# A change to a kernel

A Trainium2 kernel in raw Bass. Each change is traced through the code before it is run; then its result is given, and at the end why.

## The inputs

From the reference program:

~~~python
D_MODEL = 1024
BATCH = 1
SEQ = 256
DEPTH = 2
HEAD_DIM = 64
ROPE_THETA = 10000.0
NORM_EPS = 1e-6
NEG = -1e30
BRANCH_W = D_MODEL // 2
N_BRANCH = 4
NSA_HEADS = BRANCH_W // HEAD_DIM
NSA_KV = 2
NSA_R = NSA_HEADS // NSA_KV
CMP_LEN = 32
CMP_STRIDE = 16
CMP_HIDDEN = 256
SEL_LEN = 64
SEL_TOPK = 16
NSA_WINDOW = 512
SEL_Q_CHUNK = 32
FORCE_BONUS = 1e3
SWA_HEADS = BRANCH_W // HEAD_DIM
SWA_KV = 2
SWA_R = SWA_HEADS // SWA_KV
SWA_WINDOW = 128
Q_BLOCK = 128
CONV_CH = BRANCH_W
CONV_WIDTH = 31
POOL_CH = BRANCH_W
POOL_WINDOWS = (2, 4, 8, 16)
POOL_GROUPS = 4
POOL_GROUP_CH = POOL_CH // POOL_GROUPS
D_FF = ((8 * D_MODEL // 3) + 127) // 128 * 128
FFN_CONV_WIDTH = 3
IN_SIZES = (
    NSA_HEADS * HEAD_DIM,
    3 * 2 * NSA_KV * HEAD_DIM,
    3 * NSA_HEADS,
    SWA_HEADS * HEAD_DIM,
    2 * SWA_KV * HEAD_DIM,
    2 * CONV_CH,
    POOL_CH,
)
IN_COLS = sum(IN_SIZES)
DEPTH_2 = 1
CTX_LEN = 256
GRID_W = 64
SSD_HEADS = 16
SSD_HEAD_DIM = 64
SSD_GROUPS = 2
OFF_Z = 0
def setup_inputs(seed=0):
    out = dict(first_inputs(seed))
    for name, value in second_inputs(seed + 1).items():
        if name != "x":
            out[name + "_2"] = value
    return out
def setup_inputs(seed=0):
    import zlib
    import numpy as np
    out = dict(_drawn_inputs(seed))
    spreads = {}
    factors = {'swa_sinks': 4.641,
     'conv_b': 4.104,
     'conv_ln_b': 8.0,
     'ffn_conv_b': 4.75,
     'ctx_2': 8.0,
     'c_ctx_2': 7.734,
     'b_mod_2': 7.028,
     'conv_b_2': 8.0,
     'a_log_2': 3.998,
     'd_skip_2': 64.0,
     'ssd_norm_g_2': 28.351,
     'q_norm_g_2': 8.0,
     'k_norm_g_2': 8.0,
     'ln1_b_2': 2.768,
     'b_rg_2': 37.259,
     'b_re_2': 64.0,
     'ln2_b_2': 2.76}
    for name, (base, spread) in spreads.items():
        noise = np.random.default_rng([zlib.crc32(name.encode()), seed]).standard_normal(out[name].shape)
        drawn = base * np.exp(spread * noise) if base else spread * noise
        out[name] = jnp.asarray(drawn.astype(out[name].dtype))
    for name, factor in factors.items():
        out[name] = (out[name] * factor).astype(out[name].dtype)
    return out
~~~

## The kernel

This version passes the check below. Parts that the changes do not touch are left out, as marked.

~~~python
from contextlib import ExitStack
import numpy as np
import concourse.bass as bass
import concourse.mybir as mybir
F32 = mybir.dt.float32
F32R = mybir.dt.float32r
ALU = mybir.AluOpType
ACT = mybir.ActivationFunctionType
AX_X = mybir.AxisListType.X
P = 128
T = 256
TT = T // P
D = 1024
KD = D // P
# ... lines 15 to 18 left out
EPS = 1e-6
# ... lines 20 to 23 left out
TAPS = 31
# ... lines 25 to 84 left out
class Jobs:
    def __init__(self, psum, filled, drained, region=REGION, ring=4):
        self.psum, self.filled, self.drained, self.region, self.ring = psum, filled, drained, region, ring
        self.jobs, self.turn, self.sum, self.next = {}, {}, {}, 0
    def plan(self, name, region=None, drains=1):
        if region is None:
            region, self.next = f"a{self.next % self.ring}", self.next + 1
        before, turn = self.sum.get(region, 0), self.turn.get(region, 0)
        self.jobs[name] = (region, turn + 1, before, before + drains)
        self.turn[region], self.sum[region] = turn + 1, before + drains
    def out(self, name):
        at, width = self.region[self.jobs[name][0]]
        return self.psum[:, at:at + width]
    def claim(self, pe, name):
        region, _, before, _ = self.jobs[name]
# ... lines 100 to 103 left out
    def wait_filled(self, eng, name):
        region, turn, _, _ = self.jobs[name]
        eng.wait_ge(self.filled[region], turn)
    def drain(self, ins, name):
        ins.then_inc(self.drained[self.jobs[name][0]], 1)
    def wait_drained(self, eng, name):
        region, _, _, after = self.jobs[name]
        eng.wait_ge(self.drained[region], after)
class Signal:
    def __init__(self, sem):
        self.sem, self.n = sem, 0
    def up(self, ins):
        self.n += 1
        ins.then_inc(self.sem, 1)
    def here(self, eng, less=0):
        if self.n - less > 0:
            eng.wait_ge(self.sem, self.n - less)
# ... lines 121 to 136 left out
FIRST_C, FIRST_BA, FIRST_BG, FIRST_GATE, FIRST_UP, FIRST_WO, FIRST_FFN, FIRST_DOWN = 8, 10, 12, 14, 30, 38, 42, 64
# ... lines 138 to 140 left out
def plan_layer(jobs):
# ... lines 142 to 164 left out
    jobs.before_rounds = {r: jobs.sum.get(r, 0) for r in ("a2", "a3")}
# ... lines 166 to 174 left out
        if i == 0:
            jobs.plan("kc", "a0", drains=3)
    for i in range(2):
# ... lines 178 to 195 stand in the diff
    for c in range(2):
        for t in range(TT):
            jobs.plan(("wo", c, t), ("s0", "s1", "t", "u")[2 * t + c])
# ... lines 199 to 203 left out
    for i, r in zip(range(3, MOD_STEPS), ("s0", "s1", "t")):
        jobs.plan(("mod", i), r)
        jobs.plan(("modT", i), r)
# ... lines 207 to 213 stand in the diff
    drained = {r: sems(f"drained_{r}") for r in REGION}
    jobs = Jobs(psum, filled, drained)
    plan_layer(jobs)
# ... lines 217 to 224 left out
    conv_done = sems("conv_done")
    stat_ready = sems("stat_ready")
    lnstd_ready = sems("lnstd_ready")
# ... lines 228 to 230 left out
    cmp_p = sems("cmp_p")
# ... lines 232 to 237 left out
    ob_hi, ob_lo = sems("ob_hi"), sems("ob_lo")
# ... lines 239 to 263 left out
    ln_tm = pt_flat[:, 0:1024].rearrange("p (t c) -> p t c", t=2)
# ... lines 265 to 273 left out
    mixT, bglu, cpad, acc, tmp, mixS = (mem[k] for k in ("mixT", "bglu", "cpad", "acc", "tmp", "mixS"))
    brS = {n: mem["brS"][:, :, i, :, :] for i, n in enumerate((0, 2, 3))}
    brS[1] = mem["br1"]
    cols, rows, const = mem["cols"], mem["rows"], mem["const"]
    def K(name, a=0, b=None):
        at, width = CONST[name]
        return const[:, at + a:at + (width if b is None else b)]
# ... lines 281 to 294 left out
    stats, mv, lnstd = small[:, 104:116].rearrange("p (t s) -> p t s", t=2), small[:, 116:120].rearrange("p (t s) -> p t s", t=2), small[:, 120:122]
# ... lines 296 to 299 left out
    msq = small[:, 184:188]
    csc = mem["csc"]
# ... lines 302 to 315 left out
    def split_hi(act, n):
        before = user_before(n)
        if before is not None:
            c = SPLIT_CHUNKS[before[1]]
            act.wait_ge(used[c % SLOTS], before[0] * (N_LAYER_CHUNKS // SLOTS) + (c // SLOTS + 1))
        c = SPLIT_CHUNKS[n]
        act.wait_ge(landed[c % SLOTS], (l * (N_LAYER_CHUNKS // SLOTS) + (c // SLOTS + 1)) * 16)
        act.activation(hi_of(n), ring[:, c % SLOTS, :], ACT.Copy).then_inc(hi_ready, 1)
    def split_lo(eng, n):
        assert eng is nc.vector or n in POOL_LOWS
        half = slice(0, CH) if n not in POOL_LOWS else slice(CH // 2, CH) if eng is nc.vector else slice(0, CH // 2)
        eng.wait_ge(hi_ready, n + 1)
        eng.tensor_tensor(low_of(n)[:, half], ring[:, SPLIT_CHUNKS[n] % SLOTS, half], hi_of(n)[:, half].bitcast(F32), ALU.subtract)\
           .then_inc(lo_dve if eng is nc.vector else lo_pool, 1)
# ... lines 330 to 345 left out
    def tensor_program(pe):
# ... lines 347 to 352 left out
        def done_with(ins):
            ins.then_inc(used[(state["chunk"] - 1) % SLOTS], 1)
# ... lines 355 to 361 left out
        def transpose4(name, blocks):
            jobs.claim(pe, name)
            out = jobs.out(name)
            for i, b in enumerate(blocks):
                n = b.shape[1]
                mm = pe.transpose(out[0:n, i * P:(i + 1) * P], b, ident)
                if i == 0 and len(blocks) > 1:
                    carry(mm)
            jobs.fill(mm, name)
        def mod_half(i, half):
# ... lines 372 to 374 left out
            chunk = next_chunk().rearrange("p (k n) -> p k n", k=4)
# ... lines 376 to 435 left out
        for part in range(2):
# ... lines 437 to 465 left out
        def hid_half(kv, half):
            chunk = next_chunk().rearrange("p (l h) -> p l h", l=8)
# ... lines 468 to 487 left out
        for kv in range(2):
            for half in range(2):
                hid_half(kv, half)
                if (kv, half) == (1, 1):
# ... lines 492 to 494 left out
                    for t in range(TT):
                        mm = pe.matmul(jobs.out("gaT")[:, 24 * t:24 * t + 24], gaT[:, t * P:(t + 1) * P], K("sel", 0, 24), start=True, stop=True)
# ... lines 497 to 538 left out
        def gate_chunks(n):
            for _ in range(n):
                i = gate_at["n"]
                if i < 16:
                    if i == PAD_GATE:
                        next_chunk()
                        pe.sem_inc(used[(state["chunk"] - 1) % SLOTS], 1)
                    release(blocks_fm(("gate", i)))
                    gate_at["n"] += 1
                    if i in MOD_AFTER_GATE:
                        mod_half(*MOD_AFTER_GATE[i])
# ... lines 550 to 558 stand in the diff
            jobs.wait_drained(pe, ("rkT", t))
            jobs.wait_drained(pe, (("rqT", "rdT")[rq], t))
            for g in range(2):
                jobs.claim(pe, ("S", r, g))
# ... lines 563 to 581 left out
        def values(r):
            a, t = ROUNDS[r]
            v = ATT[a][3]
            name = ("O", max(a, 1), t)
            if a != 1:
# ... lines 587 to 593 stand in the diff
            for g in range(2):
                jobs.wait_drained(pe, ("PT", r, g))
            for kb in range(t + 1):
# ... lines 597 to 604 left out
        for r in range(len(ROUNDS) + 1):
# ... lines 606 to 615 left out
            gate_chunks(1)
            if r == 0:
                cmp_scores()
# ... lines 619 to 633 stand in the diff
                        pe.wait_ge(ob_lo, TT)
                    for name in {0: [("O", 1, 0), ("O", 1, 1)], 3: [("O", 2, 0), ("O", 2, 1)], 2: [("pool", 0), ("pool", 1)],
# ... lines 636 to 641 stand in the diff
                        out, fs = jobs.out(name)[:, b * T:(b + 1) * T], slice((2 * i + b) * P, (2 * i + b + 1) * P)
                        for k in range(4):
                            mm = pe.matmul(out, hi[:, k, fs], brS[n][:, 0, k, :], start=(k == 0), stop=False)
                            if k == 0:
                                carry(mm)
                            pe.matmul(out, hi[:, k, fs], brS[n][:, 1, k, :], start=False, stop=False)
                            mm = pe.matmul(out, lo[:, k, fs], brS[n][:, 0, k, :], start=False, stop=(k == 3))
                    jobs.fill(mm, name)
                release(name)
        for c in range(2):
            for half in range(2):
                hi, lo = (part.rearrange("p (k n) -> p k n", k=4) for part in next_split())
# ... lines 654 to 673 left out
        for j in range(FB):
            hi, lo = (part.rearrange("p (k m) -> p k m", k=KD) for part in next_split())
# ... lines 676 to 693 left out
        for i in range(FB // 2):
            hi, lo = (part.rearrange("p (q n) -> p q n", q=BLOCKS) for part in next_split())
# ... lines 696 to 718 left out
    def scalar_program(act, next_heads):
        order = Signal(a_order)
# ... lines 721 to 739 left out
        def copy_out(name, dst, src=None, scale=1.0, func=ACT.Copy):
            jobs.wait_filled(act, name)
            jobs.drain(act.activation(dst, jobs.out(name) if src is None else src, func, scale=scale), name)
# ... lines 743 to 766 left out
        for t in range(TT):
            copy_out(("qT", t), qTs[:, 0, :, t * P:(t + 1) * P], jobs.out(("qT", t)).rearrange("p (m t) -> p m t", m=4), 0.125)
        split_hi(act, FIRST_BA + 1)
        def ba_out(i):
            copy_out(("ba", i), bglu[:, 2 * i:2 * i + 2, TAPS - 1:TAPS - 1 + T], jobs.out(("ba", i)).rearrange("p (b t) -> p b t", b=2))
        ba_out(0)
        copy_out(("hid", 0), hsum[:, 0, :], jobs.out(("hid", 0))[:, 0:T])
# ... lines 774 to 776 left out
        copy_out(("bg", 0), sg[:, 0, :], func=ACT.Sigmoid)
        copy_out(("hid", 1), hsum[:, 1, :], jobs.out(("hid", 1))[:, 0:T])
        split_hi(act, FIRST_GATE)
        copy_out("gaT", small[:, 0:48], jobs.out("gaT")[:, 0:48], func=ACT.Sigmoid)
        copy_out(("bg", 1), sg[:, 1, :], func=ACT.Sigmoid)
        for t in range(TT):
            copy_out(("rqT", t), qTs[:, 1, :, t * P:(t + 1) * P], jobs.out(("rqT", t)).rearrange("p (m t) -> p m t", m=4), 0.125)
            copy_out(("rdT", t), qTs[:, 2, :, t * P:(t + 1) * P], jobs.out(("rdT", t)).rearrange("p (m t) -> p m t", m=4), 0.125)
        split_hi(act, FIRST_GATE + 1)
        for kv in range(2):
            for ht in range(2):
# ... lines 788 to 792 left out
                copy_out(("hidT", kv), dst, src, func=ACT.Gelu_apprx_tanh)
        gate_at = {"n": 0}
        def gate_out(n):
            for _ in range(n):
                i = gate_at["n"]
                if i < 16:
                    n = BRANCH_ORDER[i // 4]
                    copy_out(("gate", i), gate_of[n][:, i % 4 * 512:(i % 4 + 1) * 512], func=ACT.Sigmoid if n == BRANCH_ORDER[-1] and i > 13 else ACT.Copy)
# ... lines 801 to 812 left out
        def cmp_exps():
            for t in range(TT):
                act.wait_ge(cmp_s, t + 1)
                act.activation(csc[:, t, :], csc[:, t, :], ACT.Exp).then_inc(cmp_e, 1)
        def pool_out():
            for i in range(2):
                jobs.wait_filled(act, ("pool", i))
                for b in range(2):
                    n = 2 * i + b
                    jobs.drain(act.activation(brS[2][:, 0, n, :], jobs.out(("pool", i))[:, b * T:(b + 1) * T], ACT.Copy,
                                              scale=C("pool_s", n, n + 1)), ("pool", i))
        def out_copy(r):
            a, t = ROUNDS[r]
            if a > 0:
                copy_out(("O", a, t), brS[(0, 0, 3)[a]][:, 0, :, t * P:(t + 1) * P], jobs.out(("O", a, t)).rearrange("p (m t) -> p m t", m=4))
        def turned_out(r, g):
# ... lines 829 to 836 stand in the diff
                mod_out(MOD_AFTER_GATE[done][0])
# ... lines 838 to 856 stand in the diff
            g = gate_of[n][:, 0:blocks * 512]
            for i in range(blocks):
                jobs.wait_drained(act, ("gate", 4 * BRANCH_ORDER.index(n) + i))
# ... lines 860 to 862 left out
        gate_out(1)
        gate_hi()
        open_gates(BRANCH_ORDER[2])
# ... lines 866 to 875 stand in the diff
                                          scale=C("ln_g", b, b + 1), bias=C("ln_b", b, b + 1)), ("obT", t))
            jobs.wait_drained(act, ("obT", t))
# ... lines 878 to 884 stand in the diff
            act.activation(mixS[:, 0, 2 * i:2 * i + 2, :], mixT[:, 2 * i:2 * i + 2, :], ACT.Copy).then_inc(mix_hi, 1)
        mix_high(0)
        mix_high(1)
        split_hi(act, FIRST_WO + 1)
# ... lines 889 to 896 left out
        for c in range(2):
            for n in range(FIRST_WO + 2 + 2 * c, FIRST_WO + 4 + 2 * c):
# ... lines 899 to 937 left out
    def vector_program(dve, next_heads):
        order = Signal(v_order)
        conv = Signal(conv_done)
# ... lines 941 to 952 left out
        def low_parts(kind, turn, dst):
            for t in range(TT):
                for c in range(2):
                    dve.wait_ge(h_hi, 4 * turn + 2 * t + c + 1)
                    part = dst[:, :, 4 * c:4 * c + 4, t * P:(t + 1) * P]
                    jobs.drain(dve.tensor_tensor(part[:, 1, :, :], jobs.out((kind, t, c)).rearrange("p (m t) -> p m t", m=4),
                                                 part[:, 0, :, :].bitcast(F32), ALU.subtract), (kind, t, c))
        def mod_in(i):
# ... lines 961 to 963 left out
            jobs.drain(dve.tensor_tensor(mem["modT"][:, bass.ds(at, 4), :], jobs.out(name)[:, 0:8].rearrange("p (b v) -> p b v", v=2),
# ... lines 965 to 1014 left out
        for t in range(TT):
            jobs.wait_filled(dve, ("rkT", t))
            jobs.drain(dve.tensor_copy(rkT[:, :, t * P:(t + 1) * P], jobs.out(("rkT", t))[:, 0:384].rearrange("p (m t) -> p m t", m=3)), ("rkT", t))
        split_lo(dve, FIRST_BA + 1)
        jobs.wait_drained(dve, ("c", 1))
        for g in range(4):
# ... lines 1021 to 1037 left out
            dve.tensor_tensor(out[:, 0:16], out[:, 0:16], cpad[:, g, 16:32], ALU.subtract).then_inc(pooled, 1)
# ... lines 1039 to 1046 left out
        def conv_steps(n):
            for _ in range(n):
                i = conv_at["n"]
                if i >= 4 * TAPS:
                    return
                k, b = divmod(i, 4)
                w = C("conv_w", TAPS * b + k, TAPS * b + k + 1)
                if k == 0:
                    conv.up(dve.tensor_scalar(acc[:, b, :], bglu[:, b, 0:T], w, C("conv_b", b, b + 1), ALU.mult, ALU.add))
                else:
                    conv.here(dve, less=3)
                    conv.up(dve.scalar_tensor_tensor(out=acc[:, b, :], in0=bglu[:, b, k:k + T], scalar=w, in1=acc[:, b, :],
                                                     op0=ALU.mult, op1=ALU.add))
                conv_at["n"] += 1
        def cmp_blocks():
            jobs.wait_filled(dve, "kc")
            for g in range(2):
                jobs.drain(dve.tensor_copy(kblk[64 * g:64 * g + 64, 16 * g:16 * g + CMP_N], jobs.out("kc")[64 * g:64 * g + 64, 0:CMP_N]), "kc")
            jobs.drain(dve.tensor_tensor(vblk[:, :].rearrange("p (h d) -> p h d", h=8), bc(jobs.out("kc")[:, DH:2 * DH].unsqueeze(1), [P, 8, DH]),
                                         bc(K("blk8").unsqueeze(2), [P, 8, DH]), ALU.mult), "kc")
        def pool_low():
            for i in range(2):
                region, _, before, _ = jobs.jobs[("pool", i)]
                dve.wait_ge(drained[region], before + 2)
                for b in range(2):
                    n = 2 * i + b
                    jobs.drain(dve.scalar_tensor_tensor(out=brS[2][:, 1, n, :], in0=jobs.out(("pool", i))[:, b * T:(b + 1) * T],
                                                        scalar=C("pool_s", n, n + 1), in1=brS[2][:, 0, n, :].bitcast(F32),
                                                        op0=ALU.mult, op1=ALU.subtract), ("pool", i))
        def cmp_mask():
            for t in range(TT):
                jobs.wait_filled(dve, ("cs", t))
                s3 = csc[:, t, :].rearrange("p (h n) -> p h n", h=8)
                jobs.drain(dve.tensor_tensor(s3, jobs.out(("cs", t))[:, 0:P].rearrange("p (h n) -> p h n", h=8),
                                             bc(K("cmp_mask", 16 * t, 16 * t + 16).unsqueeze(1), [P, 8, 16]), ALU.add), ("cs", t))
                jobs.wait_drained(dve, ("cs", t))
                order.up(dve.tensor_reduce(cmax[:, t, :], s3, AX_X, ALU.max))
                order.here(dve)
                dve.tensor_tensor(s3, s3, bc(cmax[:, t, :].unsqueeze(2), [P, 8, 16]), ALU.subtract).then_inc(cmp_s, 1)
        def mask(r, g):
# ... lines 1087 to 1091 left out
            m = K("band" if a == 2 else "full_causal", 2 * P - nk, 2 * P)
            s3 = sc_of(r, g)[:, :, 0:nk]
            jobs.drain(dve.tensor_tensor(s3, jobs.out(name).rearrange("p (j k) -> p j k", j=4)[:, :, 0:nk],
# ... lines 1095 to 1103 left out
            order.here(dve)
            order.up(dve.tensor_tensor(nm, nm, sink, ALU.max))
            order.here(dve)
            order.up(dve.tensor_tensor(sinkv[:, g, :], sink, nm, ALU.subtract))
            order.here(dve)
            dve.tensor_scalar(nm, nm, -1.0, None, ALU.mult).then_inc(masked, 1)
        sinks_seen = Signal(tail_sent)
        def weigh(r, g):
# ... lines 1112 to 1114 left out
            if a == 2:
                sinks_seen.n += 1
                sinks_seen.here(dve)
                order.up(dve.tensor_tensor(d, d, sinkv[:, g, :], ALU.add))
                order.here(dve)
            order.up(dve.reciprocal(c, d))
            order.here(dve)
            if a < 2:
                order.up(dve.tensor_tensor(c, c, ga[:, t, 1 + a, :].rearrange("p (j g) -> p j g", g=2)[:, :, g], ALU.mult))
                order.here(dve)
# ... lines 1125 to 1127 left out
        def cmp_weigh():
            for t in range(TT):
                dve.wait_ge(cmp_e, t + 1)
                order.up(dve.tensor_reduce(cden[:, t, :], csc[:, t, :].rearrange("p (h n) -> p h n", h=8), AX_X, ALU.add))
                order.here(dve)
                order.up(dve.reciprocal(ccoef[:, t, :], cden[:, t, :]))
                order.here(dve)
                order.up(dve.scalar_tensor_tensor(out=ccoef[:, t, :], in0=ccoef[:, t, :], scalar=K("cmp_valid", t, t + 1),
                                                  in1=ga[:, t, 0, :], op0=ALU.mult, op1=ALU.mult))
                order.here(dve)
                s3 = csc[:, t, :].rearrange("p (h n) -> p h n", h=8)
                dve.tensor_tensor(s3, s3, bc(ccoef[:, t, :].unsqueeze(2), [P, 8, 16]), ALU.mult).then_inc(cmp_p, 1)
        def out_low(r):
            a, t = ROUNDS[r]
            if a > 0:
                region, _, before, _ = jobs.jobs[("O", a, t)]
                part = brS[(0, 0, 3)[a]][:, :, :, t * P:(t + 1) * P]
                dve.wait_ge(drained[region], before + 1)
                jobs.drain(dve.tensor_tensor(part[:, 1, :, :], jobs.out(("O", a, t)).rearrange("p (m t) -> p m t", m=4),
                                             part[:, 0, :, :].bitcast(F32), ALU.subtract), ("O", a, t))
        for r in range(len(ROUNDS) + 1):
            if r < len(ROUNDS):
                mask(r, 0)
# ... lines 1151 to 1158 stand in the diff
                cmp_blocks()
            if r == 1:
                cmp_weigh()
            if r >= 2:
                out_low(r - 2)
            if r < len(ROUNDS):
                weigh(r, 0)
                weigh(r, 1)
# ... lines 1167 to 1187 stand in the diff
                              ALU.subtract).then_inc(mix_lo, 1)
        k = 0
        for bi, n in enumerate(BRANCH_ORDER):
            dve.wait_ge(gates_ready, bi + 1)
            for i in range(4):
# ... lines 1193 to 1199 left out
                else:
                    if k >= 2:
                        dve.wait_ge(mixed, k - 1)
# ... lines 1203 to 1218 stand in the diff
        mix_low(2)
        mix_low(3)
        split_lo(dve, FIRST_WO + 1)
        def post_gain(kind, c, t):
# ... lines 1223 to 1225 left out
            jobs.drain(dve.tensor_tensor(tm[:, t, cs], jobs.out(name), R["post_mix" if kind == "wo" else "post_ffn"][:, cs], ALU.mult), name)
# ... lines 1227 to 1235 left out
        for c in range(2):
            for n in range(FIRST_WO + 2 + 2 * c, FIRST_WO + 4 + 2 * c):
# ... lines 1238 to 1246 left out
        for j in range(FB):
            u = hq[j % 2][:, (j // 2 % 2) * 512:(j // 2 % 2) * 512 + 512]
            out = jobs.out(("ffn", j))
            for step in (1, 2):
                for b in range(2):
# ... lines 1252 to 1255 left out
                    else:
                        order.here(dve, less=1)
                    ins = dve.scalar_tensor_tensor(out=u[:, b * T + step:(b + 1) * T], in0=out[:, b * T:(b + 1) * T - step], scalar=w,
                                                   in1=u[:, b * T + step:(b + 1) * T], op0=ALU.mult, op1=ALU.add)
                    if step == 2 and b == 1:
                        jobs.drain(ins, ("ffn", j))
# ... lines 1262 to 1275 left out
    def gpsimd_program(pool):
        order = Signal(g_order)
        def chain(ins):
            order.up(ins)
            order.here(pool)
        def pre_roots(turn):
            for t in range(TT):
                pool.wait_ge(squares, 2 * turn + t + 1)
                chain(pool.tensor_scalar(msq[:, t:t + 1], ss[:, t:t + 1], 1.0 / D, EPS, ALU.mult, ALU.add))
                pool.tensor_tensor(rstd[:, t:t + 1], msq[:, t:t + 1], K("mhalf", 0, 1), ALU.pow).then_inc(rstd_ready, 1)
                pool.wait_ge(rstd_ready, 4 * turn + t + 1)
        def post_roots(turn):
            for t in range(TT):
                pool.wait_ge(post_sq, 4 * turn + 3 + t)
                chain(pool.tensor_tensor(msq[:, t:t + 1], ss4[:, t, 0:1], ss4[:, t, 1:2], ALU.add))
                chain(pool.tensor_scalar(msq[:, t:t + 1], msq[:, t:t + 1], 1.0 / D, EPS, ALU.mult, ALU.add))
                pool.tensor_tensor(rstd[:, 2 + t:3 + t], msq[:, t:t + 1], K("mhalf", 0, 1), ALU.pow).then_inc(rstd_ready, 1)
# ... lines 1293 to 1300 left out
        for m in range(4):
            kv = m // 2
            for par in range(2):
                src = cdT[64 * par:64 * par + 64, m, :].rearrange("p (n r) -> p n r", r=16)
                for half in range(2):
                    s = src[:, half:half + CMP_N, :].rearrange("p n (l r) -> p l n r", r=2)[:, :, :, par]
                    ps = C("pos", 16 * kv + 8 * half, 16 * kv + 8 * half + 8)[64 * par:64 * par + 64, :]
                    ins = pool.tensor_tensor(flat[64 * par:64 * par + 64, kv, 8 * half:8 * half + 8, m % 2, :], s,
# ... lines 1309 to 1311 left out
                    else:
                        order.up(ins)
            order.here(pool)
# ... lines 1315 to 1325 stand in the diff
                jobs.wait_drained(pool, ("up", n, i))
                if k >= 4:
                    pool.wait_ge(mixed, k - 3)
# ... lines 1329 to 1334 stand in the diff
            u = hq[j % 2][:, (j // 2 % 2) * 512:(j // 2 % 2) * 512 + 512]
            pool.wait_ge(gelued, j + 1)
            if j:
# ... lines 1338 to 1342 left out
            pool.tensor_tensor(fT[:, 1, j, :], f32, fT[:, 0, j, :].bitcast(F32), ALU.subtract).then_inc(f_ready, 1)
# ... lines 1344 to 1387 left out
        for half in range(2):
# ... lines 1389 to 1435 left out
        for part, r in zip("GU", expert_regions(e)):
# ... lines 1437 to 1439 left out
MOE_ORDER = [("G", 0), ("U", 0), ("G", 1), ("U", 1), ("D", 0), ("G", 2), ("U", 2), ("D", 1), ("G", 3), ("U", 3), ("D", 2), ("D", 3)]
def block2(nc, mem, ring, landed, used, wts, psum, sems, cols_dram, rows_dram, ctx_dram, out_dram):
# ... lines 1442 to 1444 left out
    jobs = Jobs(psum, filled, drained, region, ring=3)
# ... lines 1446 to 1521 left out
    stats, mv, lstd, lms = small2(24).rearrange("p (t c s) -> p t c s", t=2, c=2), small2(4).rearrange("p (t s) -> p t s", t=2), small2(2), small2(2)
# ... lines 1523 to 1531 left out
    def K(name, a=0, b=None):
        o, width = CONST[name]
        return const[:, o + a:o + (width if b is None else b)]
# ... lines 1535 to 1544 left out
    def wait_expert(eng, step, part, e, what):
# ... lines 1546 to 1554 left out
    def split_hi(act, step, n):
        c = first_moe + n
        act.wait_ge(used[(c - SPLITS) % SLOTS], step * turns + ((c - SPLITS) // SLOTS + 1))
        act.wait_ge(landed[c % SLOTS], step * (turns * 16) + (c // SLOTS + 1) * 16)
        act.activation(split[:, n % SPLITS, 0, :], ring[:, c % SLOTS, :], ACT.Copy).then_inc(hi_ready, 1)
    def split_lo(dve, step, n):
        dve.wait_ge(hi_ready, step * len(MOE_ORDER) + (n + 1))
        dve.tensor_tensor(split[:, n % SPLITS, 1, :], ring[:, (first_moe + n) % SLOTS, :], split[:, n % SPLITS, 0, :].bitcast(F32),
                          ALU.subtract).then_inc(lo_ready, 1)
    with nc.Block() as block:
# ... lines 1565 to 1577 left out
        def _(pe):
# ... lines 1579 to 1588 left out
            def done_with(ins):
                ins.then_inc(used[(state["chunk"] - 1) % SLOTS], 1)
# ... lines 1591 to 1593 left out
            def transpose4(name, blocks, step=P):
                jobs.claim(pe, name)
                out = jobs.out(name)
                for i, b in enumerate(blocks):
                    mm = pe.transpose(out[0:b.shape[1], i * step:i * step + P], b, ident)
                    if i == 0 and len(blocks) > 1:
                        carry(mm)
                jobs.fill(mm, name)
# ... lines 1602 to 1618 left out
            def tokens(kind, tiles, names, halves=(0, 1)):
                for half in halves:
                    chunk = next_chunk().rearrange("p (k n) -> p k n", k=4)
# ... lines 1622 to 1655 left out
            for b in range(DX):
                if b % 2 == 0:
                    chunk = next_chunk().rearrange("p (k m) -> p k m", k=KD)
# ... lines 1659 to 1787 left out
            for i in range(8):
                chunk = next_chunk().rearrange("p (k n) -> p k n", k=2)
# ... lines 1790 to 1811 left out
            pe.sem_inc(used[(state["chunk"] - 1) % SLOTS], 1)
# ... lines 1813 to 1821 left out
            def expert_in(step, n):
                part, e = MOE_ORDER[n]
                hi, lo = (w.rearrange("p (k m) -> p k m", k=KD) for w in parts(step, n))
                wait_expert(pe, step, part, e, "claim")
# ... lines 1826 to 1833 left out
                mm.then_inc(filled[expert_regions(e)["GU".index(part)]], 1)
# ... lines 1835 to 1885 left out
        def _(act):
            order = Signal(a_order)
            def copy_out(name, dst, src=None, scale=1.0, func=ACT.Copy):
                jobs.wait_filled(act, name)
                jobs.drain(act.activation(dst, jobs.out(name) if src is None else src, func, scale=scale), name)
# ... lines 1891 to 1893 left out
            def scale_act(name, dst, block, shift, v):
                jobs.wait_filled(act, name)
                for b in range(4):
# ... lines 1897 to 1900 left out
                    else:
                        jobs.drain(ins, name)
# ... lines 1903 to 1952 left out
            def exps(n):
                for g in range(2):
# ... lines 1955 to 1958 left out
                    jobs.drain(act.activation(p[:, n % 2, g, :], jobs.out(("S", n, g)), ACT.Exp, bias=nm[:, k:k + 1], accum_out=dn[:, k:k + 1]),
# ... lines 1960 to 2050 left out
        def _(dve):
            order = Signal(v_order)
            def chain(ins):
                order.up(ins)
                order.here(dve)
# ... lines 2056 to 2060 left out
            def scale_in(name, dst, block, shift, v):
                jobs.wait_filled(dve, name)
                for b in range(4):
# ... lines 2064 to 2067 left out
                    else:
                        jobs.drain(ins, name)
# ... lines 2070 to 2074 left out
            jobs.drain(dve.tensor_tensor(dtr[:, :, :], jobs.out("dt")[:, 0:128].rearrange("p (i h) -> p i h", i=4),
# ... lines 2076 to 2131 left out
            def taps(b):
# ... lines 2133 to 2135 left out
                for n, k in enumerate((0, 1, 3, 4)):
                    sh = k - 2
                    lo, hi = max(0, -sh), T - max(0, sh)
                    ins = dve.scalar_tensor_tensor(out=dst[:, :, lo:hi], in0=src[:, :, lo + sh:hi + sh], scalar=C("conv_w", 5 * b + k, 5 * b + k + 1),
# ... lines 2140 to 2142 left out
                    else:
                        jobs.drain(ins, ("xbc", b))
# ... lines 2145 to 2151 left out
            jobs.drain(dve.tensor_copy(acs[:, :, :], jobs.out("cum")[:, 0:256].rearrange("p (i h) -> p i h", i=4)), "cum")
            jobs.wait_drained(dve, "cum")
            dve.tensor_tensor(dw[:, :, :], acs[:, :, 32:64], acs[:, :, 0:32], ALU.subtract).then_inc(diff_ready, 1)
            dve.wait_ge(decays, 3)
            dve.tensor_tensor(dw[:, :, :], dw[:, :, :], dt[:, :, :], ALU.mult).then_inc(dw_ready, 1)
            for t in range(TT):
# ... lines 2158 to 2160 left out
                jobs.drain(dve.tensor_tensor(cb[:, t, 1, :, :], src, bc(K("tri_l").unsqueeze(1), [P, 2, P]), ALU.mult), ("cb", t))
            slot = {0: 0, 1: 0, 2: 1, 3: 3, 4: 3, 5: 2}
            prev = {1: 0, 2: 0, 4: 3, 5: 3}
            for n, (i, d) in enumerate(STATES):
                for g in range(2):
# ... lines 2166 to 2168 left out
                    if n in prev:
# ... lines 2170 to 2172 left out
                        jobs.drain(dve.tensor_tensor(dst, dst, jobs.out(name), ALU.add), name)
                    else:
                        jobs.drain(dve.tensor_copy(dst, jobs.out(name)), name)
                    jobs.wait_drained(dve, name)
                    dve.sem_inc(h_ready, 1)
            def decay_diffs(n):
                t, g, quad = UNITS[n]
                for d in range(2):
# ... lines 2181 to 2187 left out
                    for h in range(4):
# ... lines 2189 to 2193 left out
                        else:
                            jobs.drain(ins, name)
                    jobs.wait_drained(dve, name)
                    dve.sem_inc(aq_diff, 1)
            def gather_y(t, g):
# ... lines 2199 to 2203 left out
                jobs.drain(dve.tensor_tensor(yy, jobs.out(name), yy, ALU.add), name)
                jobs.wait_drained(dve, name)
                for d in range(2):
# ... lines 2207 to 2209 left out
                    jobs.drain(dve.tensor_tensor(tb.rearrange("p (h c) -> p h c", c=DH), jobs.out(name).rearrange("p (h c) -> p h c", c=DH),
# ... lines 2211 to 2230 left out
            for n in range(len(PAIRS)):
                if n % 2 == 1:
                    jobs.wait_filled(dve, ("PT", n - 1, 1))
                    jobs.drain(dve.tensor_copy(pt[:, (n - 1) % 2, 1, :], jobs.out(("PT", n - 1, 1))), ("PT", n - 1, 1))
# ... lines 2235 to 2242 left out
            for t in range(TT):
                for h in range(2):
                    name = ("mixT", h, t)
                    jobs.wait_filled(dve, name)
                    jobs.drain(dve.tensor_tensor(mixT[:, 4 * h:4 * h + 4, t * P:(t + 1) * P], jobs.out(name).rearrange("p (b t) -> p b t", b=4),
# ... lines 2248 to 2256 left out
            def residual(v, which, sources):
                for t in range(TT):
# ... lines 2259 to 2265 left out
                    dve.bn_aggr(mv[:, t, :], stats[:, t, :, :].rearrange("p c s -> p (c s)")).then_inc(ln_stat, 1)
# ... lines 2267 to 2272 left out
            def out_source(t, c):
# ... lines 2274 to 2276 left out
                def done(ins):
                    jobs.drain(ins, name)
# ... lines 2279 to 2287 left out
            for t in range(TT):
                for c in range(2):
                    dve.wait_ge(h_hi, 2 * t + c + 1)
                    part = hfS[:, :, 4 * c:4 * c + 4, t * P:(t + 1) * P]
                    dve.tensor_tensor(part[:, 1, :, :], hf[:, 4 * c:4 * c + 4, t * P:(t + 1) * P], part[:, 0, :, :].bitcast(F32),
                                      ALU.subtract).then_inc(h_lo, 1)
# ... lines 2294 to 2299 left out
            jobs.drain(dve.tensor_tensor(lg[:, :, :], jobs.out("route")[:, 0:40].rearrange("p (t n) -> p t n", t=2),
# ... lines 2301 to 2317 left out
            dve.tensor_tensor(es[:, :, :], es[:, :, :], bc(r2b.unsqueeze(2), [P, 2, 4]), ALU.subtract).then_inc(r_logits, 1)
# ... lines 2319 to 2333 left out
            for t in range(TT):
                ins = dve.tensor_tensor(comb[:, t, :].rearrange("p (g e) -> p g e", g=4), bc(goh[:, t, :].unsqueeze(2), [P, 4, 4]),
# ... lines 2336 to 2350 left out
            def hidden_lo(step, e):
                dve.wait_ge(hid_hi, step * EXPERT_STEP + (e + 3))
                dve.tensor_tensor(hidS[:, e % 2, 1, :], hid[:, e % 2, :], hidS[:, e % 2, 0, :].bitcast(F32), ALU.subtract).then_inc(hid_ready, 1)
# ... lines 2354 to 2400 left out
        def _(pool):
            order = Signal(g_order)
            def chain(ins):
                order.up(ins)
                order.here(pool)
            def inv_roots(turn, dst, total, n, sig, eps=EPS, scratch=None):
                w = dst.shape[1]
                chain(pool.tensor_scalar(scratch[:, 0:w], total, 1.0 / n, eps, ALU.mult, ALU.add))
                pool.tensor_tensor(dst, scratch[:, 0:w], K("mhalf", 0, w), ALU.pow).then_inc(sig, 1)
# ... lines 2410 to 2447 left out
            def ln_roots(v):
                for t in range(TT):
                    pool.wait_ge(ln_stat, v * TT + t + 1)
                    chain(pool.tensor_scalar(lms[:, 0:1], mv[:, t, 1:2], 1.0, LN_EPS, ALU.mult, ALU.add))
                    pool.tensor_tensor(lstd[:, t:t + 1], lms[:, 0:1], K("mhalf", 0, 1), ALU.pow).then_inc(ln_std, 1)
# ... lines 2453 to 2469 left out
def build_program(nc, x_in, ctx_in, cond, weights, cols, rows, cols2, rows2, const, out):
    with ExitStack() as ctx:
        keep = dict(x=(TT, D), const=(N_CONST,), cond=(16 + MODS,), cvec=(KD, 32), modT=(MODS, 2))
        mem = {k: ctx.enter_context(nc.sbuf_tensor(f"sb_{k}", [P, *s], F32)) for k, s in keep.items()}
# ... lines 2474 to 2485 left out
        with ExitStack() as first:
# ... lines 2487 to 2520 left out
            with nc.Block() as block:
# ... lines 2522 to 2535 left out
                def _(pool):
# ... lines 2537 to 2539 left out
                    pool.memset(mem1["bglu"][:, :, 0:TAPS - 1], 0.0).then_inc(zeroed, 1)
# ... lines 2541 to 2603 left out
    up, gates, ffn = n_split(gate_val), [], []
# ... lines 2605 to 2679 left out
~~~

## The check

Each version is built for the chip and then run in the instruction-level simulator with its race detector on. The run must end, and the outputs must be finite and agree with the reference within bounds. A version can fail by a data race, a semaphore race, a deadlock, NaN or inf, wrong values, a read of memory that it has not written, or a refusal by the build. The simulator fills memory that was never written with NaN and refuses most reads of bytes that still belong to an earlier tile.

## Change 1, to the kernel above

~~~diff
--- before.py
+++ after.py
@@ -178,18 +178,18 @@
         jobs.plan(("pool", i), ("t", "u")[i], drains=4)
     for t in range(TT):
         jobs.plan(("cs", t), ("u", "t")[t])
-    for t in range(TT):
-        jobs.plan(("cpT", t), "u")
+    jobs.plan("cpT", "u")
     for a, t in ROUNDS:
         if a >= 1:
             jobs.plan(("O", a, t), "u", drains=2)
     for i in range(MOD_STEPS // 2):
         jobs.plan(("mod", i), "t")
         jobs.plan(("modT", i), "t")
-    for t in range(TT):
-        jobs.plan(("convT", t))
     for n in BRANCH_ORDER:
         for i in range(4):
+            if (n, i) == CONV_BEFORE:
+                for t in range(TT):
+                    jobs.plan(("convT", t))
             if (n, i) in OB_BEFORE:
                 jobs.plan(("obT", OB_BEFORE[(n, i)]), drains=4)
             jobs.plan(("up", n, i))
@@ -207,7 +207,8 @@
     for c in range(2):
         for t in range(TT):
             jobs.plan(("down", c, t), ("s0", "s1", "t", "u")[2 * t + c])
-OB_BEFORE = {(0, 2): 0, (3, 0): 1}
+CONV_BEFORE = (0, 3)
+OB_BEFORE = {(3, 1): 0, (3, 2): 1}
 BRANCH_ORDER = (2, 0, 3, 1)
 def layer_block(nc, l, mem, ring, ring_low, landed, used, wts, psum, sems, cols_dram, rows_dram, turner_in, placed, wait_x, wait_scratch):
     filled = {r: sems(f"filled_{r}") for r in REGION}
@@ -550,9 +551,8 @@
                     if i in TURN_AFTER_GATE:
                         mod_turn(TURN_AFTER_GATE[i])
         def cmp_out():
-            for t in range(TT):
-                pe.wait_ge(cmp_p, t + 1)
-                transpose4(("cpT", t), [csc[:, t, :]])
+            pe.wait_ge(cmp_p, TT)
+            transpose4("cpT", [csc[:, t, :] for t in range(TT)])
         def scores(r):
             a, t = ROUNDS[r]
             _, rq, rk, _ = ATT[a]
@@ -587,7 +587,7 @@
                 jobs.claim(pe, name)
             if a == 0:
                 jobs.wait_drained(pe, "kc")
-                jobs.wait_drained(pe, ("cpT", t))
+                jobs.wait_drained(pe, "cpT")
                 for j in range(4):
                     pe.matmul(jobs.out(name)[:, j * P:(j + 1) * P], vblk[:, j * P:(j + 1) * P], mem["cpT"][:, t, :], start=(j == 0), stop=False,
                               skip_group_check=True)
@@ -619,15 +619,17 @@
             if r >= 1:
                 values(r - 1)
         gate_chunks(16)
-        for t in range(TT):
-            pe.wait_ge(conv_done, 4 * TAPS)
-            transpose4(("convT", t), [acc[:, b, t * P:(t + 1) * P] for b in range(4)])
+        def conv_turns(n, i):
+            if (n, i) == CONV_BEFORE:
+                for t in range(TT):
+                    pe.wait_ge(conv_done, 4 * TAPS)
+                    transpose4(("convT", t), [acc[:, b, t * P:(t + 1) * P] for b in range(4)])
+            if (n, i) in OB_BEFORE:
+                t = OB_BEFORE[(n, i)]
+                jobs.wait_drained(pe, ("convT", t))
+                transpose4(("obT", t), [ln_tm[:, t, b * P:(b + 1) * P] for b in range(4)])
         for bi, n in enumerate(BRANCH_ORDER):
             for half in range(2):
-                if (n, 2 * half) in OB_BEFORE:
-                    t = OB_BEFORE[(n, 2 * half)]
-                    jobs.wait_drained(pe, ("convT", t))
-                    transpose4(("obT", t), [ln_tm[:, t, b * P:(b + 1) * P] for b in range(4)])
                 hi, lo = (part.rearrange("p (k n) -> p k n", k=4) for part in next_split())
                 if half == 0:
                     if n == 1:
@@ -636,6 +638,7 @@
                                  1: []}[n]:
                         jobs.wait_drained(pe, name)
                 for i in range(2):
+                    conv_turns(n, 2 * half + i)
                     name = ("up", n, 2 * half + i)
                     jobs.claim(pe, name)
                     for b in range(2):
@@ -829,8 +832,12 @@
             a, t = ROUNDS[r]
             n = (t + 1) * 512
             copy_out(("PT", r, g), pt[:, g, 0:t + 1, :, :].rearrange("p k j q -> p (k j q)"), jobs.out(("PT", r, g))[:, 0:n])
-        def gate_step():
+        def cmp_copy():
+            copy_out("cpT", mem["cpT"][:, :, :].rearrange("p t q -> p (t q)"), jobs.out("cpT")[:, 0:TT * P])
+        def gate_step(between=None):
             gate_out(1)
+            if between is not None:
+                between()
             gate_hi()
             done = gate_at["n"] - 1
             if MOD_AFTER_GATE.get(done, (0, 0))[1] == 1:
@@ -838,19 +845,16 @@
         for r in range(len(ROUNDS) + 1):
             if r < len(ROUNDS):
                 exps(r, 0)
-                if r == 1:
-                    cmp_exps()
                 exps(r, 1)
-            gate_step()
+            gate_step(cmp_copy if r == 1 else None)
             if r == 0:
                 pool_out()
-            if r == 1:
-                for t in range(TT):
-                    copy_out(("cpT", t), mem["cpT"][:, t, :], jobs.out(("cpT", t))[:, 0:P])
             if r >= 1:
                 for g in range(2):
                     turned_out(r - 1, g)
             gate_step()
+            if r == 0:
+                cmp_exps()
             if r >= 1:
                 out_copy(r - 1)
         def open_gates(n, blocks=4):
@@ -866,10 +870,11 @@
         gate_out(1)
         gate_hi()
         open_gates(BRANCH_ORDER[3], 2)
-        split_hi(act, FIRST_UP + 2)
-        split_hi(act, FIRST_UP + 3)
+        for n in range(FIRST_UP + 2, FIRST_UP + 6):
+            split_hi(act, n)
         for t in range(TT):
-            split_hi(act, FIRST_UP + 4 + t)
+            if t == 1:
+                split_hi(act, FIRST_UP + 6)
             jobs.wait_filled(act, ("obT", t))
             for b in range(4):
                 jobs.drain(act.activation(acc[:, b, t * P:(t + 1) * P], jobs.out(("obT", t))[:, b * P:(b + 1) * P], ACT.Silu,
@@ -878,7 +883,7 @@
             jobs.wait_drained(act, ("up", BRANCH_ORDER[0], 3))
             act.activation(brS[1][:, 0, :, t * P:(t + 1) * P], acc[:, :, t * P:(t + 1) * P], ACT.Copy).then_inc(ob_hi, 1)
         load_rows(act, "post_mix", 2 * D, mem["rows_mix"][:, :, :].rearrange("p i c -> p (i c)"), mix_rows_in)
-        for n in range(FIRST_UP + 6, FIRST_WO + 1):
+        for n in range(FIRST_UP + 7, FIRST_WO + 1):
             split_hi(act, n)
         def mix_high(i):
             act.wait_ge(mixed, 9 + i)
@@ -1151,8 +1156,6 @@
                 mask(r, 1)
             if 2 * r - 1 in TURN_AFTER_GATE:
                 mod_in(TURN_AFTER_GATE[2 * r - 1])
-            if r == 1:
-                cmp_mask()
             split_lo(dve, FIRST_GATE + 2 * r + 1)
             if r == 0:
                 pool_low()
@@ -1167,21 +1170,25 @@
             split_lo(dve, FIRST_GATE + 2 * r + 2)
             if 2 * r in TURN_AFTER_GATE:
                 mod_in(TURN_AFTER_GATE[2 * r])
+            if r == 0:
+                cmp_mask()
             conv_steps(12)
         split_lo(dve, FIRST_GATE + 15)
         out_low(len(ROUNDS) - 1)
-        conv_steps(4 * TAPS)
+        conv_steps(8)
         split_lo(dve, FIRST_UP)
-        for t in range(TT):
-            jobs.wait_filled(dve, ("convT", t))
-            order.up(dve.bn_stats(stats[:, t, :], jobs.out(("convT", t))))
-            order.here(dve)
-            dve.bn_aggr(mv[:, t, :], stats[:, t, :]).then_inc(stat_ready, 1)
-        for t in range(TT):
-            dve.wait_ge(lnstd_ready, t + 1)
-            jobs.drain(dve.tensor_scalar(ln_tm[:, t, :], jobs.out(("convT", t)), mv[:, t, 0:1], lnstd[:, t:t + 1],
-                                         ALU.subtract, ALU.mult), ("convT", t))
+        conv_steps(6)
         split_lo(dve, FIRST_UP + 1)
+        def conv_norm():
+            for t in range(TT):
+                jobs.wait_filled(dve, ("convT", t))
+                order.up(dve.bn_stats(stats[:, t, :], jobs.out(("convT", t))))
+                order.here(dve)
+                dve.bn_aggr(mv[:, t, :], stats[:, t, :]).then_inc(stat_ready, 1)
+            for t in range(TT):
+                dve.wait_ge(lnstd_ready, t + 1)
+                jobs.drain(dve.tensor_scalar(ln_tm[:, t, :], jobs.out(("convT", t)), mv[:, t, 0:1], lnstd[:, t:t + 1],
+                                             ALU.subtract, ALU.mult), ("convT", t))
         def mix_low(i):
             dve.wait_ge(mix_hi, i + 1)
             dve.tensor_tensor(mixS[:, 1, 2 * i:2 * i + 2, :], mixT[:, 2 * i:2 * i + 2, :], mixS[:, 0, 2 * i:2 * i + 2, :].bitcast(F32),
@@ -1203,16 +1210,21 @@
                     dst = tmp[:, k % 2, :]
                     k += 1
                 jobs.drain(dve.tensor_tensor(dst, jobs.out(name), g2, ALU.mult), name)
-                if i % 2 == 1:
+                if (n, i + 1) == CONV_BEFORE:
+                    conv_norm()
+                if (n, i + 1) == (3, 3):
+                    for t in range(TT):
+                        dve.wait_ge(ob_hi, t + 1)
+                        part = brS[1][:, :, :, t * P:(t + 1) * P]
+                        dve.tensor_tensor(part[:, 1, :, :], acc[:, :, t * P:(t + 1) * P], part[:, 0, :, :].bitcast(F32),
+                                          ALU.subtract).then_inc(ob_lo, 1)
+                if i % 2 == 0:
+                    conv_steps(3)
+                else:
                     chunk = 2 * bi + i // 2
-                    if chunk == 4:
-                        for t in range(TT):
-                            dve.wait_ge(ob_hi, t + 1)
-                            part = brS[1][:, :, :, t * P:(t + 1) * P]
-                            dve.tensor_tensor(part[:, 1, :, :], acc[:, :, t * P:(t + 1) * P], part[:, 0, :, :].bitcast(F32),
-                                              ALU.subtract).then_inc(ob_lo, 1)
                     if chunk < 7:
                         split_lo(dve, FIRST_UP + chunk + 2)
+                    conv_steps(5 if chunk < 2 else 4 * TAPS)
                     if chunk == 6:
                         mix_low(0)
                         mix_low(1)
@@ -1315,11 +1327,12 @@
         for n in POOL_LOWS:
             split_lo(pool, n)
             pool.wait_ge(lo_pool, n - POOL_LOWS[0] + 1)
-        for t in range(TT):
-            pool.wait_ge(stat_ready, t + 1)
-            chain(pool.tensor_scalar(msq[:, 2:3], mv[:, t, 1:2], 1.0, EPS, ALU.mult, ALU.add))
-            pool.tensor_tensor(lnstd[:, t:t + 1], msq[:, 2:3], K("mhalf", 0, 1), ALU.pow).then_inc(lnstd_ready, 1)
-            pool.wait_ge(lnstd_ready, t + 1)
+        def conv_roots():
+            for t in range(TT):
+                pool.wait_ge(stat_ready, t + 1)
+                chain(pool.tensor_scalar(msq[:, 2:3], mv[:, t, 1:2], 1.0, EPS, ALU.mult, ALU.add))
+                pool.tensor_tensor(lnstd[:, t:t + 1], msq[:, 2:3], K("mhalf", 0, 1), ALU.pow).then_inc(lnstd_ready, 1)
+                pool.wait_ge(lnstd_ready, t + 1)
         k = 0
         for n in BRANCH_ORDER[1:]:
             for i in range(4):
@@ -1329,6 +1342,8 @@
                 dst = mixT[:, 2 * i:2 * i + 2, :].rearrange("p b t -> p (b t)")
                 pool.tensor_tensor(dst, dst, tmp[:, k % 2, :], ALU.add).then_inc(mixed, 1)
                 k += 1
+                if (n, i + 1) == CONV_BEFORE:
+                    conv_roots()
         post_roots(0)
         pre_roots(1)
         for j in range(FB):
~~~

### Trace

**Step 1. The hunks in order.**
- `plan_layer`, region u: two `("cpT", t)` jobs become one `"cpT"` with one drain. `convT` 0 and 1 move from before all up jobs to just before `("up", 0, 3)`.
- Constants: `CONV_BEFORE = (0, 3)`. `OB_BEFORE` moves to (3,1) and (3,2).
- `cmp_out`: one wait `cmp_p >= 2`, then one two-block transpose into u.
- `values`: waits for `"cpT"` drained.
- Tensor engine: `conv_turns(n, i)` runs before each up claim.
- Scalar: new `cmp_copy`, called between `gate_out` and `gate_hi` in the first gate step of r=1. `cmp_exps` moves to the end of r=0. Splits FIRST_UP+2..5 precede obT 0 and +6 precedes obT 1.
- Vector: `cmp_mask` moves to the end of r=0. The conv taps spread into the branch loop. `conv_norm` follows up (0,2) and `ob_lo` follows up (3,2).
- Pool: `conv_roots` runs after the add for (0,2).

**Step 2. Do plan order and issue order agree on the ring?** Branch order is 2, 0, 3, 1. Call the region of up(2,0) x0. Planned: up20 x0, up21 x1, up22 x2, up23 x3, up00 x0, up01 x1, up02 x2, convT0 x3, convT1 x0, up03 x1, up30 x2, obT0 x3, up31 x0, obT1 x1, up32 x2, up33 x3, up10 x0. The tensor engine calls `conv_turns(n, 2 * half + i)` before `jobs.claim(pe, name)`, which gives the same sequence. The total number of ring jobs is unchanged. Drain counts are one per convT (`tensor_scalar`) and four per obT (four activations). The orders match.

**Step 3. Does conv finish before it is needed?** Taps total 4*31 = 124. ROUNDS has the (a, t) pairs; with a in 0..2 and t in 0..1 it has six, so the loop runs seven times: 7*12 = 84. Then 8 and 6 give 98. Branch 2 adds 3, 5, 3, 5, giving 114. Branch 0 adds 3 at i=0, giving 117. At i=1, chunk is 2, so `conv_steps(5 if chunk < 2 else 4 * TAPS)` runs the remaining 7. Even with another round count, this call runs everything left. `conv_norm` comes after the drain of (0,2), when `(n, i + 1) == CONV_BEFORE`, so all 124 increments are issued before Vector waits on convT.

**Step 4. Is there a cycle around `conv_norm`?** The tensor engine fills up(0,2), then waits `conv_done >= 124`. It claims x3 (up23 drained) and x0 (up00 drained); Vector did both. Vector does `bn_stats`, `bn_aggr` and `stat_ready`, then waits `lnstd_ready`. Pool must get there: it waits up(0,2) drained, which Vector did before `conv_norm`, adds with k=2 (no `mixed` wait), then runs `conv_roots`. Vector's own `mixed >= k - 1` waits concern earlier adds. Both tiles are filled before any drain is required. No cycle.

**Step 5. Can the Scalar splits lock against obT?** `split_hi` waits for the previous user of its buffer. The buffer count is in an unseen line. The old order issued +4 before obT 0, which the tensor engine filled before chunk +3, so only chunks through +2 were complete. That fits a reuse distance of two or more. In the new order, +5 precedes obT 0, filled inside chunk +4 before up(3,1); chunk +3 is complete by then, distance two. Split +6 precedes obT 1, filled after `next_split` for +5, with chunk +4 complete: again two. Chunk +3 needs the conv taps, which end after `split_lo(+4)`; that needs hi +4, which at distance two needs chunk +2, finished before convT. Open.

**Step 6. The low halves.** `split_lo(+5)` is at (0,3), after `conv_norm`, and hi +5 waits at most for chunk +3, which up(0,3) completes. `split_lo(+6)` is at (3,1). Scalar reaches hi +6 after obT 0, filled before up(3,1); obT 0 needs only convT0 drained. `ob_lo` is at i=2 of branch 3 and waits `ob_hi` 1 and 2; obT 1 is filled before up(3,2), and Scalar needs only hi +6 before it. Hi +7 comes later, and `split_lo(+7)` is at (3,3). The order of `hi_ready` increments stays ascending: 2,3,4,5,6,7.

**Step 7. Memory around the moved norm.** `ln_tm` lies over `pt_flat`. It is written after up(0,2), well after `out_low(len(ROUNDS) - 1)` saw the last value product filled, and matmuls complete in program order. It is read by obT after `wait_drained(pe, ("convT", t))`. Scalar overwrites `acc` only after obT is filled, behind both convT transposes. Could mixS, which Scalar writes on `mixed >= 9`, touch these bytes? The ninth add follows up(1,0), after both obT jobs. Further aliases of `bglu` or `acc` are in lines left out. `bglu` is now read during branch 2 and early branch 0. Among the printed writers there are mixT and tmp, which have separate `mem` keys; whether those share bytes is not printed.

**Step 8. Pool's `msq`.** `conv_roots` uses column 2, chained, with `lnstd_ready` awaited before the next t and before `post_roots`. The `order` count follows program order, so its new place is consistent.

**Step 9. The compressed branch at r=0.** Region u: pool 1, cs 0, cpT, then O. Region t: pool 0, cs 1, then mod. The tensor engine runs `cmp_scores` in r=0. It needs pool drained, done by `pool_out` on Scalar and `pool_low`, and the key blocks from `cmp_blocks`; `pool_low` and `cmp_blocks` are earlier on Vector than the new `cmp_mask`. `split_lo(FIRST_GATE + 2)` precedes it and needs the hi from Scalar's first gate step. Scalar's `cmp_exps` at the end of r=0 waits `cmp_s`. Vector needs for it only `exps(0, *)`, pool output and that hi, all issued earlier. It closes.

**Step 10. `cmp_copy` before `gate_hi` in r=1.** It waits for cpT filled, hence `cmp_p >= 2`. Vector in r=1 runs mask, mask, `split_lo(FIRST_GATE + 3)`, then `cmp_weigh`. Initial his are +0 and +1; gate steps 0 and 1 in r=0 give +2 and +3. So +3 exists and +4, held behind `cmp_copy`, is not needed. The `cmp_out` call is in lines left out. Line 618 and the printed part of the loop exclude it after the second gate, so it stands before it and needs no gate beyond 2. A modulation turn before it that waits on this gate step would lock, but those tables are not printed.

**Step 11. Operands of the joined transpose.** Each block is [128,128], output columns 0..127 and 128..255, in one 512-column bank. A transpose needs no accumulation, so the second flag clear loses no data, as the Trainium skill's PSUM page states. The copy reads 256 columns into `mem["cpT"]` of 2*128. `values` at t=0 and t=1 reads after the single drain. Scalar may read PSUM, fp32 to SBUF.

**Step 12. Weighing.** No fault was found in counts, regions or waits. The riskiest new access is Vector's read of convT inside the branch loop with `ln_tm` consumed by obT. It is closed by `jobs.wait_filled(dve, ("convT", t))`, the full `conv_steps` at chunk 2, and `jobs.wait_drained(pe, ("convT", t))`. The remaining risks are unseen aliases of `bglu` or `acc` and the unseen modulation schedule. The forecast is a pass.

Verdict before the run: it passes the check (chance of passing: 87 in 100).

### Result

The version passed the check. It also gave the right result on a Trainium2 chip.

## Why change 1 passed

A near version deadlocked:

~~~text
DeadlockException: Deadlock detected!
simulate(): machine quiescent with 49 timeline(s) still parked — deadlock:
  core 0 I-11248: parked on SemWait { wait: SyncWait { sync_type: semaphore, id: 145, ant_name: Some("stat_ready_0"), wait_mode: sem_ge_imm, wait_value: Some(1), wait_reg: None }, receive_overhead_ns: 35 }
  core 0 I-15905: parked on SemWait { wait: SyncWait { sync_type: semaphore, id: 104, ant_name: Some("used_0"), wait_mode: sem_ge_reg, wait_value: None, wait_reg: Some("SP_tmp_99") }, receive_overhead_ns: 0 }
[cut]
~~~

From that version to this one:

~~~diff
--- before.py
+++ after.py
@@ -1328,9 +1328,10 @@
             split_lo(pool, n)
             pool.wait_ge(lo_pool, n - POOL_LOWS[0] + 1)
-        for t in range(TT):
-            pool.wait_ge(stat_ready, t + 1)
-            chain(pool.tensor_scalar(msq[:, 2:3], mv[:, t, 1:2], 1.0, EPS, ALU.mult, ALU.add))
-            pool.tensor_tensor(lnstd[:, t:t + 1], msq[:, 2:3], K("mhalf", 0, 1), ALU.pow).then_inc(lnstd_ready, 1)
-            pool.wait_ge(lnstd_ready, t + 1)
+        def conv_roots():
+            for t in range(TT):
+                pool.wait_ge(stat_ready, t + 1)
+                chain(pool.tensor_scalar(msq[:, 2:3], mv[:, t, 1:2], 1.0, EPS, ALU.mult, ALU.add))
+                pool.tensor_tensor(lnstd[:, t:t + 1], msq[:, 2:3], K("mhalf", 0, 1), ALU.pow).then_inc(lnstd_ready, 1)
+                pool.wait_ge(lnstd_ready, t + 1)
         k = 0
         for n in BRANCH_ORDER[1:]:
@@ -1342,4 +1343,6 @@
                 pool.tensor_tensor(dst, dst, tmp[:, k % 2, :], ALU.add).then_inc(mixed, 1)
                 k += 1
+                if (n, i + 1) == CONV_BEFORE:
+                    conv_roots()
         post_roots(0)
         pre_roots(1)
~~~

The fragile place is the meeting of Vector, Tensor and Pool inside branch 0. Vector's `conv_norm()` now stands after the drain of `("up", 0, 2)`. To reach it, Vector must first pass `dve.wait_ge(mixed, k - 1)`. For (0,2) k is 2, so it needs `mixed >= 1`, which Pool's add for (0,0) supplies.

In this version Pool enters the branch loop first, makes the adds for (0,0), (0,1) and (0,2), and only then calls `conv_roots()` under `if (n, i + 1) == CONV_BEFORE`. Its k is 0, 1 and 2 there, below the `k >= 4` guard, so no `mixed` wait stops it. Vector can therefore reach `bn_aggr`, raise `stat_ready` and receive `lnstd_ready`.

The near version kept Pool's `pool.wait_ge(stat_ready, t + 1)` ahead of the whole loop. Pool waits for statistics that Vector issues after (0,2), while Vector waits for an add that Pool has not issued. The message names `stat_ready_0` at value 1, which matches t = 0. That Vector's `mixed` wait is the other half follows from the code, since the printed part of the message does not show it. The `used_0` wait is likely downstream. The deciding rule comes from the code: each engine's waits run in program order, and these two close a cycle.

The trace in hindsight. Step 4 decided it: it put Pool's adds before `conv_roots` and tied Vector's `mixed` waits to earlier adds, though it did not spell out `mixed >= 1` at (0,2).

Step 6 is false in "obT 0 needs only convT0 drained": `conv_turns` also stands behind `next_split` for FIRST_UP+4 and behind up(3,0). Its "Scalar needs only hi +6 before it" omits the obT 0 activations and the `ob_hi` copy. Step 9's "Vector needs for it only" omits `jobs.wait_filled(dve, ("cs", t))`.

Steps 5, 7 and 10 rested on left-out lines: split buffer count, aliases and modulation tables. The simulator pass leaves no deadlock or reported race there in that run; the chip run separately gave right results.

To carry over. When a producer's signal moves into a loop that two engines run in lockstep, check that the consumer's wait moves past every loop step the producer needs before it can signal.
